# A change to a kernel

A Trainium2 kernel in raw Bass. Each change is traced through the code before it is run; then its result is given, and at the end why.

## The inputs

From the reference program:

~~~python
D_MODEL = 1024
BATCH = 1
SEQ = 512
DEPTH = 1
SSM_WIDTH = D_MODEL // 2
ATTN_WIDTH = D_MODEL - SSM_WIDTH
SSM_GROUP = 16
SSM_GROUPS = SSM_WIDTH // SSM_GROUP
SSM_STATE = 64
DT_MIN = 1e-3
DT_MAX = 1e-1
DA_HEADS = 4
DA_VDIM = ATTN_WIDTH // DA_HEADS
DA_QKDIM = DA_VDIM // 2
Q_BLOCK = 128
ROPE_THETA = 10000.0
MEM_LEN = 256
X_HEADS = 4
X_HEAD_DIM = D_MODEL // X_HEADS
N_EXPERTS = 64
TOP_K = 8
N_EXPERT_GROUPS = 8
TOPK_GROUPS = 4
D_EXPERT = D_MODEL // 4
D_SHARED = D_EXPERT
ROUTED_SCALE = 2.5
MOE_BLOCK = 128
EPS = 1e-6
kernel_name = "hybrid_s5_diffattn_moe_layer"
~~~

The reference program's inputs, by name, type and shape:

~~~text
x: float32 [1, 512, 1024]
mem: float32 [1, 256, 1024]
positions: int32 [1, 512]
g_mix: float32 [1, 1024]
w_in: float32 [1, 1024, 2048]
a_re: float32 [1, 32, 64]
a_im: float32 [1, 32, 64]
log_dt: float32 [1, 32]
b_re: float32 [1, 32, 64, 16]
b_im: float32 [1, 32, 64, 16]
c_re: float32 [1, 32, 16, 64]
c_im: float32 [1, 32, 16, 64]
d_skip: float32 [1, 512]
w_glu: float32 [1, 512, 512]
g_ssm_out: float32 [1, 512]
lam_q1: float32 [1, 64]
lam_k1: float32 [1, 64]
lam_q2: float32 [1, 64]
lam_k2: float32 [1, 64]
g_sub: float32 [1, 128]
w_out: float32 [1, 1024, 1024]
g_x: float32 [1, 1024]
g_mem: float32 [1, 1024]
wq_x: float32 [1, 1024, 1024]
wk_x: float32 [1, 1024, 1024]
wv_x: float32 [1, 1024, 1024]
wo_x: float32 [1, 1024, 1024]
g_ffn: float32 [1, 1024]
w_router: float32 [1, 1024, 64]
router_bias: float32 [1, 64]
w_gate: float32 [1, 64, 1024, 256]
w_up: float32 [1, 64, 1024, 256]
w_down: float32 [1, 64, 256, 1024]
ws_gate: float32 [1, 1024, 256]
ws_up: float32 [1, 1024, 256]
ws_down: float32 [1, 256, 1024]
g_final: float32 [1024]
~~~

## The kernel

This version passes the check below. Parts that the changes do not touch are left out, as marked.

~~~python
import math
from contextlib import ExitStack
import numpy as np
import concourse.bass as bass
from concourse import mybir
ALU = mybir.AluOpType
ACT = mybir.ActivationFunctionType
AX = mybir.AxisListType
F32 = mybir.dt.float32
I32 = mybir.dt.int32
U32 = mybir.dt.uint32
P = 128
D = 1024
S = 512
NT = S // P
# ... lines 16 to 26 left out
DE = 256
# ... lines 28 to 41 left out
C_ID, C_ONE, C_CAUSAL, C_FREQ, C_SLOT, C_BEFORE, C_FOLD, C_KEY, C_EPS = 0, 128, 192, 320, 352, 356, 420, 484, 485
# ... lines 43 to 135 left out
def hybrid_layer(nc, t, consts, out):
    ctx = ExitStack()
    def sb(name, shape, dt=F32):
        return ctx.enter_context(nc.sbuf_tensor(name, shape, dt))
    def sem(name):
        return ctx.enter_context(nc.semaphore(name))
    h = sb("h", [P, NT, D])
    tok = sb("tok", [P, NT * D])
    act_t = sb("act_t", [P, NC_D * S])
    z = sb("z", [P, NT * 2048])
    dw = sb("dw", [P, 3, 2048])
    ring = sb("ring", [P, 4, 6144])
    cst = sb("cst", [P, NCONST])
    pcol = sb("pcol", [P, NROWS])
    gcat = sb("gcat", [P, NC_D])
    st = sb("st", [P, 96])
    ti = sb("ti", [P, 8], I32)
    ps = ctx.enter_context(nc.psum_tensor("ps", [P, 8, 512], F32))
    tok3 = tok[:].rearrange("p (i d) -> p i d", i=NT)
    at3 = act_t[:].rearrange("p (c n) -> p c n", c=NC_D)
    z3 = z[:].rearrange("p (i d) -> p i d", i=NT)
    ringf = ring[:].rearrange("p a b -> p (a b)")
    ident = cst[:, C_ID:C_ID + P]
    ones = cst[:, C_ONE:C_ONE + NE]
    fold = cst[:, C_FOLD:C_FOLD + NE]
    causal = cst[:, C_CAUSAL:C_CAUSAL + P]
    def view(base, off, *dims):
        n = int(np.prod(dims))
        v = base[:, off:off + n]
        names = "abcd"[:len(dims)]
        if len(dims) == 1:
            return v
        return v.rearrange("p (%s) -> p %s" % (" ".join(names), " ".join(names)),
                           **{k: d for k, d in zip(names, dims)})
    K = 256
    bp = view(ringf, 0, 2, NPR, P)
    cab = [view(ringf, 16 * K, NPR, 2, P), view(ringf, 32 * K, NPR, 2, P)]
    toep = view(ringf, 48 * K, G, P)
    t1 = view(ringf, 64 * K, 2048)
    sx = [view(ringf, 64 * K, NPR, NCH), view(ringf, 68 * K, NPR, NCH)]
    ya = ringf[:, 72 * K:80 * K]
    small = view(ya, 0, 8, 256)
    braw, bbar = [small[:, 0, :], small[:, 1, :]], [small[:, 2, :], small[:, 3, :]]
    ccol = [small[:, 4, :], small[:, 5, :]]
    cz = [small[:, 0:2, :], small[:, 6:8, :]]
    craw = [small[:, 6, :], small[:, 7, :]]
    kvx = ringf[:, 80 * K:96 * K]
    prow = kvx[0:96, 4096 - P:4096]
    ab = [view(kvx, 0, 2048), view(kvx, 8 * K, 2048)]
    un2 = kvx[0:NCH, :]
    tr = [view(kvx, 0, NPR, NCH), view(kvx, 4 * K, NPR, NCH)]
    magt = view(kvx, 8 * K, NPR, NCH)
    tr2 = view(kvx, 12 * K, NPR, NCH)
    un = tok[0:NCH, :].rearrange("p (s d) -> p s d", s=CH)
    ut = view(act_t, 0, G, NCH)
    rot = [view(act_t, 8 * K, NPR, NCH), view(act_t, 12 * K, NPR, NCH)]
    angles = [view(ringf, 8 * K, NPR, NCH), view(ringf, 12 * K, NPR, NCH)]
    LATE_BANKS = (6, 7, 0, 1)
    un_y = tok[:, 0:2048].rearrange("p (s d) -> p s d", s=CH)
    y3 = view(ringf, 48 * K, NT, SW)
    qt = view(ringf, 0, HEADS, S)
    kt = view(ringf, 8 * K, HEADS, S)
    wt = view(act_t, 0, 2, NT, P)
    gl = [view(ringf, (16 + i * 8) * K, NT, SW) for i in range(4)]
    ygt = view(ringf, 64 * K, 4, S)
    dsk = z3[:, 0, SW:2 * SW]
    mem_junk = view(ringf, 8 * K, 2, D)
    memt = view(ya, 0, NC_D, MEM)
    kx = view(kvx, 0, NC_D, MEM)
    vx = view(kvx, 8 * K, 2, D)
    qx = view(z, 0, NC_D, S)
    pt = view(z, 16 * K, 8, S)
    pcr = view(ya, 0, 2, 4, MEM)
    st2 = sb("st2", [P, 64])
    rs_x, rs_q, rs_m = st2[:, 44:48], st2[:, 48:52], st2[:, 52:56]
    csl = sb("csl", [P, max(2 * NT * DQ // 2, NLATE + NE)])
    csn = csl[:, 0:2 * NT * DQ // 2].rearrange("p (t i f) -> p t i f", t=2, i=NT)
    rsc = view(ringf, 0, 512)
    sm = sb("sm", [P, 24, 16])
    pw = sb("pw", [P, 2, 9, 16])
    pup = view(ringf, 4 * K, 2, 8, 16)
    tg = nc.dram_tensor("normed_tokens", (S, D), F32, kind="Internal").ap()
    yr = nc.dram_tensor("expert_rows", (S * TOPK, D), F32, kind="Internal").ap()
    tvd = nc.dram_tensor("slot_values", (NE, S), F32, kind="Internal").ap()
    blocks = []
    def half_blocks(name, ncb):
        w = t[name][0]
        for cb in range(ncb):
            for hf in range(2):
                src = w[hf * 512:(hf + 1) * 512, cb * 512:(cb + 1) * 512].rearrange("(c p) n -> p c n", p=P)
                blocks.append((name, cb, hf, [(lambda v: v.rearrange("p (c n) -> p c n", c=4), src)]))
    half_blocks("w_in", 4)
    blocks.append(("mem", 0, 0, [(lambda v: v.rearrange("p (m d) -> p m d", m=2),
                                  t["mem"][0].rearrange("(m p) d -> p m d", p=P))]))
    half_blocks("wk_x", 2)
    half_blocks("wv_x", 2)
    blocks.append(("w_glu", 0, 0, [(lambda v: v.rearrange("p (c n) -> p c n", c=4),
                                    t["w_glu"][0].rearrange("(c p) n -> p c n", p=P))]))
    for part, rows in enumerate((slice(SW, D), slice(0, SW))):
        for cb in range(2):
            src = t["w_out"][0][rows, cb * 512:(cb + 1) * 512].rearrange("(c p) n -> p c n", p=P)
            blocks.append(("w_out", part, cb, [(lambda v: v.rearrange("p (c n) -> p c n", c=4), src)]))
    half_blocks("wq_x", 2)
    half_blocks("wo_x", 2)
    for hf in range(2):
        blocks.append(("ws_gu", 0, hf, [
            (lambda v, j=j: v.rearrange("p (c j n) -> p c j n", c=4, j=2)[:, :, j, :],
             t[nm][0][hf * 512:(hf + 1) * 512, :].rearrange("(c p) n -> p c n", p=P))
            for j, nm in enumerate(("ws_gate", "ws_up"))]))
    blocks.append(("ws_down", 0, 0, [(lambda v: v.rearrange("p (c n) -> p c n", c=2),
                                      t["ws_down"][0].rearrange("(c p) n -> p c n", p=P))]))
    index = {b[:3]: i for i, b in enumerate(blocks)}
    dw_loaded = [sem(f"dw_loaded{i}") for i in range(3)]
    dw_target, run = [], [0, 0, 0]
    for i, b in enumerate(blocks):
# ... lines 251 to 346 left out
    s_orde = sem("row_order_by_token_evac")
# ... lines 348 to 353 left out
    s_tab = sem("slot_tables_ready")
    s_sh = sem("shared_filled")
    s_shs = sem("shared_silu_ready")
    s_shh = sem("shared_hidden_ready")
    s_sht = sem("shared_turned")
    s_she = sem("shared_turned_evac")
# ... lines 360 to 363 left out
    s_tvc = sem("slot_values_copied")
# ... lines 365 to 385 left out
    for name, cb, hf, _ in blocks:
# ... lines 387 to 405 left out
    sha = view(tok, 0, NT, DE)
    shat = view(tok, D, 2, S)
# ... lines 408 to 416 left out
    keys, above, earlier = smf[0:NE, 128:192], smf[0:NE, 192:256], smf[0:NE, 0:NE]
# ... lines 418 to 460 left out
        after = [x for x in range(NE) if LAST_ROUND[x] > r]
# ... lines 462 to 491 left out
    def _(sp):
        sp.dma_start(cst[:], consts[:, 0:NCONST]).then_inc(s_x[0], 16)
        for hf in range(2):
            cols = slice(hf * 512, (hf + 1) * 512)
            sp.dma_start(h[:, :, cols], t["x"][0].rearrange("(i p) d -> p i d", p=P)[:, :, cols]).then_inc(s_x[hf], 16)
# ... lines 497 to 558 left out
        sp.wait_ge(s_tvc, 2)
# ... lines 560 to 563 left out
        sp.wait_ge(s_tab, 1)
# ... lines 565 to 616 left out
        for i in range(NT):
            for n in range(2):
                cols = slice(n * 512, (n + 1) * 512)
                sp.wait_ge(s_fin, 2 * i + n + 1)
                sp.dma_start(out[0, i * P:(i + 1) * P, cols], h[:, i, cols]).then_inc(s_out, 16)
        sp.wait_ge(s_out, 16 * 2 * NT)
    @block.tensor
    def _(pe):
        def turn(done, n_tok, src, waits, chunks=range(NC_D)):
            for c in chunks:
                for i in range(n_tok):
                    for s, v in waits(c, i):
                        pe.wait_ge(s, v)
                    ins = pe.transpose(ps[:, c, i * P:(i + 1) * P], src[:, i, c * P:(c + 1) * P], ident)
# ... lines 631 to 661 left out
        pe.transpose(ps[:, 7, 0:NROWS], prow[0:NROWS, :], ident[0:NROWS, 0:NROWS]).then_inc(s_pc, 1)
# ... lines 663 to 669 left out
        for cb in range(4):
            if cb == 0:
                waits = []
            elif cb == 1:
                pe.wait_ge(s_par, 16 * 17)
                for ri in range(2):
                    for kk in range(2):
                        ins = pe.transpose(ps[:, 7, (ri * 2 + kk) * P:(ri * 2 + kk + 1) * P],
                                           craw[ri][:, kk * P:(kk + 1) * P], ident)
# ... lines 679 to 705 left out
        for n in range(8):
# ... lines 707 to 711 left out
            for k in range(4 * q, 4 * q + 4):
                ins = pe.transpose(ps[:, (n + 2) % 8, (k % 4) * P:(k % 4 + 1) * P], ab[ri][:, k * P:(k + 1) * P], ident)
# ... lines 714 to 716 left out
        for b in range(4):
            for c in (2 * b, 2 * b + 1):
                for m in range(2):
                    ins = pe.transpose(ps[:, 2 + b, (c % 2) * MEM + m * P:(c % 2) * MEM + (m + 1) * P],
                                       memn[:, m, c * P:(c + 1) * P], ident)
            ins.then_inc(s_mt, 1)
        pe.wait_ge(s_un2, 1)
        for g in range(G):
# ... lines 725 to 728 left out
            ins = pe.transpose(ps[:, LATE_BANKS[g // 8], (g % 8) * NCH:(g % 8 + 1) * NCH], un2[:, g * P:(g + 1) * P],
                               ident[0:NCH, 0:NCH])
# ... lines 731 to 740 left out
        for w in range(2):
            for hd in range(HEADS):
# ... lines 743 to 746 left out
                for i in range(NT):
                    ins = pe.transpose(ps[:, 2 + hd, i * P:(i + 1) * P],
                                       z3[:, i, SW * (1 + w) + hd * P:SW * (1 + w) + (hd + 1) * P], ident)
# ... lines 750 to 793 left out
        def scores(u):
# ... lines 795 to 797 left out
            for m in range(2):
                rows = slice(m * DQ, (m + 1) * DQ)
# ... lines 800 to 802 left out
        def turn_weights(u):
# ... lines 804 to 807 left out
            for j in range(i + 1):
                ins = pe.transpose(ps[:, 4 + u % 2, j * P:(j + 1) * P],
                                   z3[:, 2 * (u % 2), 2 * SW + j * P:2 * SW + (j + 1) * P], ident)
# ... lines 811 to 833 left out
        def turn_gelu(c):
# ... lines 835 to 839 left out
            for i in range(NT):
                ins = pe.transpose(ps[:, 7, i * P:(i + 1) * P], gl[0][:, i, c * P:(c + 1) * P], ident)
# ... lines 842 to 856 left out
        def turn_half(bank0, src, ready):
            for c in range(4):
                for i in range(NT):
                    if c == 0:
                        pe.wait_ge(ready, i + 1)
                    ins = pe.transpose(ps[:, bank0 + c, i * P:(i + 1) * P], src[:, i, c * P:(c + 1) * P], ident)
                ins.then_inc(s_tf, 1)
        def out_part(part, cb, bank0, bank_waits=()):
# ... lines 865 to 881 left out
        for cb in range(2):
# ... lines 883 to 893 left out
        def cross_turn(i):
            pe.wait_ge(s_w, NU + i + 1)
            for q in range(8):
                ins = pe.transpose(ps[:, 2 * i + q // 4, (q % 4) * P:(q % 4 + 1) * P],
                                   pcr[:, i % 2, q // 2, (q % 2) * P:(q % 2 + 1) * P], ident)
                if q % 4 == 3:
                    ins.then_inc(s_wtf, 1)
        def cross_out(half, heads):
            cols = slice(half * 256, (half + 1) * 256)
            pe.wait_ge(s_wte, NU + 4 * (half + 1))
            for hd in heads:
                for b in range(2):
                    for m in range(2):
                        ins = pe.matmul(ps[:, 4 * half + hd, b * 256:(b + 1) * 256],
                                        vx[:, m, hd * 256 + b * P:hd * 256 + (b + 1) * P], pt[:, 2 * hd + m, cols],
# ... lines 909 to 918 left out
        cross_turn(3)
        cross_out(0, range(2, 4))
        cross_out(1, range(4))
        for cb in range(2):
            dense([("wo_x", cb, 0), ("wo_x", cb, 1)], 4 * cb, NT, tokens_lhs, weight_rhs, s_wox,
                  bank_waits=[[(s_coea, 2), (s_coev, 2)], [], [(s_coea, 4), (s_coev, 4)], []] if cb == 0 else ())
        turn(s_tf, NT, h, lambda c, i: [(s_h2, c + 4)] if c % 4 == 0 and i == 0 else [])
        pe.wait_ge(s_tea, 16)
        pe.wait_ge(s_tev, 16)
        pe.wait_ge(s_rt, 16 * 4)
        for c in range(NC_D):
            rows = slice((c % 2) * NE, (c % 2 + 1) * NE)
            ins = pe.matmul(ps[rows, 1, :], wr[:, c, :], at3[:, c, :], start=(c < 2), stop=(c >= NC_D - 2))
        ins.then_inc(s_lg, 1)
        def logits():
            pe.wait_ge(s_sgm, 1)
            for i in range(NT):
                ins = pe.matmul(ps[:, 0, i * NE:(i + 1) * NE], half_logits[:, i * P:(i + 1) * P], fold,
                                start=True, stop=True)
            ins.then_inc(s_lg, 1)
        def slot_values():
            pe.wait_ge(s_cnt, 1)
            for i in range(NT):
                ins = pe.matmul(ps[0:NE, 0, 0:NE], ones, scr[:, 3, i * NE:(i + 1) * NE],
                                start=(i == 0), stop=(i == NT - 1))
            for i in range(NT):
                ins = pe.matmul(ps[0:NE, 0, NE:NE + 1], scr[:, 3, i * NE:(i + 1) * NE], ones[:, 0:1],
                                start=(i == 0), stop=(i == NT - 1))
            ins.then_inc(s_cntf, 1)
            pe.wait_ge(s_cnt, 2)
            for i in range(NT):
                ins = pe.transpose(ps[0:NE, 1, i * P:(i + 1) * P], scr[:, 7, i * NE:(i + 1) * NE], ident)
            ins.then_inc(s_vt, 1)
        def row_order():
            pe.wait_ge(s_cnt, 3)
            pe.matmul(ps[0:NE, 2, :], earlier, tv[0:NE, :], start=True, stop=True).then_inc(s_cntf, 1)
            for i in range(NT):
                ins = pe.matmul(ps[:, 3, i * NE:(i + 1) * NE], tv[0:NE, i * P:(i + 1) * P], earlier,
                                start=True, stop=True)
            ins.then_inc(s_ord, 1)
        def expert_ids():
            pe.wait_ge(s_cnti, 1)
            pe.matmul(ps[0:1, 0, 2 * NE:2 * NE + TO_LOW], exp_of[0:NE, 0:1], place[:, 0:TO_LOW], start=True, stop=True)
            pe.matmul(ps[0:1, 0, 2 * NE + TO_LOW:3 * NE], exp_of[0:NE, 0:1], place[:, 2 * NR + FROM_HIGH:3 * NR],
                      start=True, stop=True).then_inc(s_srf, 1)
        def tables(bank, *columns):
            for span in columns:
                for q, k, lo, hi in table_spans(span):
                    ins = pe.matmul(ps[q * QW:(q + 1) * QW, bank, lo:hi], ts_[0:NE, k * QW:(k + 1) * QW],
                                    place[:, q * NR + lo:q * NR + hi], start=True, stop=True)
            ins.then_inc(s_srf, 1)
        def low_tables():
            pe.wait_ge(s_srt, 1)
            tables(0, (FROM_HIGH, TO_LOW))
# ... lines 973 to 983 stand in the diff
            pe.wait_ge(xg_ld[r % 4], 16 * (r // 4 + 1))
# ... lines 985 to 1001 stand in the diff
                                    start=(c == 0), stop=(c == 1))
                ins.then_inc(s_shd, 1)
        pe.wait_ge(s_srt, 2)
        tables(3, (0, FROM_HIGH), (TO_LOW, NR))
        def down(j, waits):
            for s, v in waits:
                pe.wait_ge(s, v)
            for n in range(2):
                for c in range(2):
                    ins = pe.matmul(ps[:, 5 + n, :], htt[j % 2][:, c, :], ring_wd(j)[:, c, n * 512:(n + 1) * 512],
                                    start=(c == 0), stop=(c == 1))
            ins.then_inc(e_y, 1)
        def column_tiles(r):
            kind, xs, _ = UNITS[r]
            width = {"F": P, "G": P, "H": 2 * QW, "M": 2 * QW, "T": QW, "U": QW}[kind]
            return [(slice(n * width, (n + 1) * width), xs[n * width // QW]) for n in range(P // width)]
        def round_gate_up(r):
            for x in range(NE):
                if FIRST_ROUND[x] == r:
                    pe.wait_ge(ring_gu[BUF[x]], 32 * NTH[x])
            pe.wait_ge(e_xt, r + 1)
            if r == 1:
                pe.wait_ge(s_tab, 3)
            for c in range(NC_D):
                for rows, x in column_tiles(r):
                    ins = pe.matmul(ps[rows, 2 + r % 2, :], xtt[r % 2][:, c, rows], ring_wgu(BUF[x])[:, :, c, :],
                                    start=(c == 0), stop=(c == NC_D - 1))
            ins.then_inc(e_gu, 1)
        def round_down(r):
            for x in range(NE):
                if FIRST_ROUND[x] == r:
                    pe.wait_ge(ring_dn[BUF[x]], 16 * NTH[x])
            pe.wait_ge(e_hte, r + 1)
            if r:
                pe.wait_ge(e_ye, r)
            else:
                pe.wait_ge(s_h3, 2 * NT)
            for n in range(2):
                for c in range(2):
                    for rows, x in column_tiles(r):
                        ins = pe.matmul(ps[rows, 5 + n, :], htt[r % 2][:, c, rows],
                                        ring_wd(BUF[x])[:, c, n * 512:(n + 1) * 512], start=(c == 0), stop=(c == 1))
            ins.then_inc(e_y, 1)
        def turn_hidden(r):
            pe.wait_ge(e_hid, r + 1)
            if r == 0:
                pe.wait_ge(s_h3, NT + 1)
            for c in range(2):
                ins = pe.transpose(ps[:, 4, c * P:(c + 1) * P], hid[r % 2][:, c:DE:2], ident)
            ins.then_inc(e_ht, 1)
        def expert(e, j, it, held, first=False, last=False):
            pe.wait_ge(ring_gu[j], it * 32 + 32 * (held + 1))
            pe.wait_ge(e_xt, e + 1)
            for c in range(NC_D):
# ... lines 1056 to 1058 left out
            if not last:
                pe.wait_ge(xg_ld[(j + 1) % 4], it * 16 + 16 * (NR // 4 + 1 + (j + 1) // 4))
                for c in range(NC_D):
                    ins = pe.transpose(ps[:, c // 4, (c % 4) * P:(c % 4 + 1) * P],
                                       xg[(j + 1) % 4][:, c:D:NC_D], ident)
# ... lines 1064 to 1068 left out
            for c in range(2):
                ins = pe.transpose(ps[:, 4, c * P:(c + 1) * P], hid[j % 2][:, c:DE:2], ident)
            ins.then_inc(e_ht, 1)
        def one_pass(p):
            base, itb = p * NE + NR, p * (NE // 4)
            pe.wait_ge(xg_ld[0], p * (4 * NE) + 16 * (NR // 4 + 1))
            for c in range(NC_D):
                ins = pe.transpose(ps[:, c // 4, (c % 4) * P:(c % 4 + 1) * P], xg[0][:, c:D:NC_D], ident)
# ... lines 1077 to 1085 left out
        for r in range(NR):
            round_gate_up(r)
            if r + 1 < NR:
                turn_tokens(r + 1)
# ... lines 1090 to 1093 left out
        def sum_right_halves(loads, rounds):
            for i in range(NT):
                pe.matmul(ps[:, i, :], ident, h[:, i, 512:D], start=True, stop=False)
# ... lines 1097 to 1116 left out
        with pe.Else():
            with pe.Fori(0, PASSES) as p:
                pe.wait_ge(s_srt, p + 3)
                pe.sem_inc(s_pc, 1)
                pe.transpose(ps[:, 0, 0:NE], pass_ts[0:NE, :], ident[0:NE, 0:NE]).then_inc(s_srf, 1)
                pe.wait_ge(s_tab, p + 4)
# ... lines 1123 to 1125 left out
    def _(act):
# ... lines 1127 to 1140 left out
        def turned(first, gain, n_tok, dst):
            for c in range(0, NC_D, 2):
                act.wait_ge(s_tf, first + c + 1)
                if gain is None:
                    act.activation(dst[:, c, :], ps[:, c, 0:n_tok], ACT.Copy).then_inc(s_tea, 1)
                else:
                    act.activation(dst[:, c, :], ps[:, c, 0:n_tok], ACT.Copy, scale=gain[:, c:c + 1]).then_inc(s_tea, 1)
# ... lines 1148 to 1156 left out
        link(act.activation(pcol[:], ps[:, 7, 0:NROWS], ACT.Copy))
        act.activation(gcat[:, 0:4], pcol[:, R_GSSM:R_GSSM + 4], ACT.Copy).then_inc(s_pce, 1)
        turned(0, pcol[:, R_GMIX:R_GMIX + 8], S, at3)
        squares(0, NT, h, tok3, D, [[(s_x[0], 32), (s_x[1], 16)]] + [[]] * 3)
        roots(1, slice(0, NT), slice(8, 8 + NT))
# ... lines 1162 to 1172 left out
        for i in range(NT):
# ... lines 1174 to 1176 left out
            act.activation(z3[:, i, 0:SW], ps[:, i, :], ACT.Copy, scale=rs_x[:, i:i + 1]).then_inc(s_zu, 1)
        act.wait_ge(s_pc, 2)
        for ri in range(2):
            for kk in range(2):
                act.activation(ccol[ri][:, kk * P:(kk + 1) * P], ps[:, 7, (ri * 2 + kk) * P:(ri * 2 + kk + 1) * P],
                               ACT.Copy).then_inc(s_bce, 1)
        act.wait_ge(s_zero, 2)
        for ri in range(2):
            act.wait_ge(s_ca, ri + 1)
            src = (t1, ab[1])[ri]
            for a in range(2):
                rows = slice(a * NS, (a + 1) * NS)
                for q in range(2):
                    act.activation(cab[ri][rows, 8 * q:8 * q + 8, a, :],
                                   src[rows, q * 1024:(q + 1) * 1024].rearrange("p (k n) -> p k n", k=8),
                                   ACT.Copy).then_inc(s_cab, 1)
        squares(4, 2, memn, mem_junk, D, [[(dw_loaded[I_MEM % 3], dw_target[I_MEM])], []])
        roots(2, slice(4, 6), slice(12, 14))
        for i in range(NT):
            act.wait_ge(s_z, 12 + i + 1)
            act.activation(z3[:, i, 3 * SW:4 * SW], ps[:, 4 + i, :], ACT.Copy, scale=rs_x[:, i:i + 1]).then_inc(s_zu, 1)
        act.wait_ge(s_zero, 3)
        act.wait_ge(s_k, 1)
        for q in range(4):
            act.activation(toep_parts[q][0], toep_parts[q][1], ACT.Copy).then_inc(s_ke, 1)
        for k in range(4):
            act.wait_ge(s_abt, k + 1)
            act.activation(bp[:, 0, 4 * k:4 * k + 4, :], ps[:, 2 + k, :].rearrange("p (k n) -> p k n", k=4), ACT.Copy
# ... lines 1205 to 1207 left out
        act.activation(un2[:, 0:2048].rearrange("n (g s c) -> n s g c", g=16, s=CH),
                       un.rearrange("n s (g c) -> n s g c", g=G)[:, :, 0:16, :], ACT.Copy).then_inc(s_un2, 1)
        for q in range(4):
            act.wait_ge(s_ut, q + 1)
            act.activation(ut[:, 8 * q:8 * q + 8, :], ps[:, LATE_BANKS[q], :].rearrange("p (g n) -> p g n", g=8), ACT.Copy
                           ).then_inc(s_ute, 1)
        for c in range(NC_D):
            act.wait_ge(s_mt, c // 2 + 1)
            act.activation(memt[:, c, :], ps[:, 2 + c // 2, (c % 2) * MEM:(c % 2 + 1) * MEM], ACT.Copy,
                           scale=pcol[:, R_GMEM + c:R_GMEM + c + 1]).then_inc(s_mte, 1)
        for q in range(8):
# ... lines 1219 to 1221 left out
            act.activation((qt, kt)[q // 4][:, q % 4, :], ps[:, 2 + q % 4, :], ACT.Copy,
                           scale=(DQ ** -0.5, 1.0)[q // 4]).then_inc(s_qkta, 1)
        def mem_out(n, bank):
            act.wait_ge(s_kv, n + 1)
            if n < 8:
                act.activation(kx[:, n, :], ps[:, bank, 0:MEM], ACT.Copy).then_inc(s_kve, 1)
            else:
                cb, r = divmod(n - 8, 4)
                at = cb * 512 + (r % 2) * 256
                act.activation(vx[:, r // 2, at:at + 256], ps[:, bank, 0:256], ACT.Copy).then_inc(s_kve, 1)
# ... lines 1232 to 1234 left out
        for b in range(0, 4, 2):
            act.wait_ge(s_y, b + 1)
            act.activation(un_y.rearrange("n s (k c) -> n k s c", k=NPR)[:, 4 * b:4 * b + 4],
                           ps[:, 4 + b, :].rearrange("n (k s c) -> n k s c", k=4, s=CH), ACT.Copy).then_inc(s_yea, 1)
# ... lines 1239 to 1249 left out
        def outputs(i):
# ... lines 1251 to 1256 left out
            act.activation(tok3[:, i, SW:D], ps[:, 6, :], ACT.Copy).then_inc(s_oe, 1)
        exps(0)
        for u in range(NU):
# ... lines 1260 to 1275 left out
            act.activation(wt[:, u % 2, 0:u // HEADS + 1, :],
                           ps[:, 4 + u % 2, 0:n].rearrange("p (j q) -> p j q", q=P), ACT.Copy).then_inc(s_wte, 1)
            if 0 <= u - GELU_TURN_AT < 4:
                c = u - GELU_TURN_AT
                act.wait_ge(s_ygt, c + 1)
                act.activation(ygt[:, c, :], ps[:, 7, :], ACT.Copy, scale=0.5).then_inc(s_yge, 1)
        outputs(NT - 1)
        roots(3, slice(16, 32), slice(68, 84))
# ... lines 1284 to 1287 left out
        def turned_half(first, bank0, chunk0):
            for c in range(0, 4, 2):
                act.wait_ge(s_tf, first + c + 1)
                act.activation(at3[:, chunk0 + c, :], ps[:, bank0 + c, :], ACT.Copy, scale=gcat[:, chunk0 + c:chunk0 + c + 1]
                               ).then_inc(s_tea, 1)
        turned_half(8, 0, 4)
        squares(0, NT, gl[2], gl[3], SW, [[(s_y3, i + 1)] for i in range(NT)])
        turned_half(12, 4, 0)
        roots(4, slice(0, NT), slice(8, 8 + NT))
        turned(16, pcol[:, R_GX:R_GX + 8], S, at3)
        squares(0, NT, h, tok3, D, [[(s_h1, 16)]] + [[]] * 3)
        roots(5, slice(0, NT), slice(8, 8 + NT))
        for q in range(0, 8, 2):
            act.wait_ge(s_qx, q + 1)
            act.activation(qx[:, q, :], ps[:, q, :], ACT.Copy).then_inc(s_qxea, 1)
        def cross_exps(i):
            act.wait_ge(s_mx, NU + i + 1)
            if i >= 2:
                act.wait_ge(s_wtf, NU + 2 * (i - 1))
            for hd in range(4):
                act.activation(pcr[:, i % 2, hd, :], ps[:, 2 * i + hd // 2, (hd % 2) * MEM:(hd % 2 + 1) * MEM],
                               ACT.Exp, bias=st[:, 16 + 4 * (i % 2) + hd:17 + 4 * (i % 2) + hd], scale=rs_q[:, i:i + 1],
                               accum_out=st[:, 24 + 4 * (i % 2) + hd:25 + 4 * (i % 2) + hd]).then_inc(s_e, 1)
        def cross_turned(i):
            for q in range(2):
                act.wait_ge(s_wtf, NU + 2 * i + q + 1)
                act.activation(pt[:, 4 * q:4 * q + 4, i * P:(i + 1) * P],
                               ps[:, 2 * i + q, :].rearrange("p (q n) -> p q n", q=4), ACT.Copy).then_inc(s_wte, 1)
        cross_exps(0)
        cross_exps(1)
        cross_exps(2)
        cross_turned(0)
        cross_turned(1)
        cross_exps(3)
        cross_turned(2)
        cross_turned(3)
        for n in range(0, 8, 2):
            half, hd = divmod(n, 4)
            act.wait_ge(s_co, n + 1)
            act.activation(at3[:, 2 * hd:2 * hd + 2, half * 256:(half + 1) * 256],
                           ps[:, n, :].rearrange("p (q n) -> p q n", q=2), ACT.Copy).then_inc(s_coea, 1)
        act.activation(st2[:, 60:61], st2[:, 62:63], ACT.Sqrt)
        turned(24, pcol[:, R_GFFN:R_GFFN + 8], S, at3)
        squares(0, NT, h, tok3, D, [[(s_h2, 8)]] + [[]] * 3)
        act.wait_ge(s_sq, 18)
        act.activation(st[:, 8:8 + NT], st[:, 0:NT], ACT.Sqrt, scale=1.0 / D, bias=eps).then_inc(s_sd, 1)
        act.activation(st2[:, 61:62], st2[:, 62:63], ACT.Sigmoid)
        act.wait_ge(s_dev, 2)
        act.wait_ge(s_lg, 2)
        for i in range(NT):
            act.activation(scr[:, 0, i * NE:(i + 1) * NE], ps[:, 0, i * NE:(i + 1) * NE], ACT.Sigmoid,
                           scale=rs_m[:, i:i + 1]).then_inc(s_sgm, 1)
        for i in range(NT):
            act.activation(tp[:, i, :], h[:, i, :], ACT.Copy, scale=rs_m[:, i:i + 1]).then_inc(s_tp, 1)
        act.wait_ge(s_cnt, 3)
        act.activation(tvs, ps[0:NE, 1, :], ACT.Copy).then_inc(s_tvc, 1)
        for i in range(NT):
            act.wait_ge(s_sh, i + 1)
            act.activation(sha[:, i, :], ps[:, 4 + i, 0:DE], ACT.Silu, scale=rs_m[:, i:i + 1]).then_inc(s_shs, 1)
        act.wait_ge(s_ord, 1)
        act.wait_ge(s_cnti, 1)
# ... lines 1349 to 1357 stand in the diff
            if not first:
                down_out(e - 1, (j - 1) % 4)
        def down_out(e, j):
            act.wait_ge(e_y, e + 1)
            if not (isinstance(e, int) and e < 2):
                act.wait_ge(y_out[j % 2], scattered(e, j))
            act.activation(yo[j % 2], ps[:, 5:7, :].rearrange("p a b -> p (a b)"), ACT.Copy).then_inc(e_ye, 1)
        def moe_round(r):
            act.wait_ge(e_gu, r + 1)
            act.activation(slu[r % 2], ps[:, 2 + r % 2, 0:DE], ACT.Silu).then_inc(e_si, 1)
            if r:
                down_out(r - 1, (r - 1) % 4)
        def one_pass(p):
            base = p * NE + NR
            for j in range(4):
                expert(base + j, j, first=(j == 0))
            with act.Fori(1, NE // 4 - 1) as it:
                for j in range(4):
                    expert(it * 4 + base + j, j)
            for j in range(4):
                expert(base + (NE - 4 + j), j)
            down_out(base + (NE - 1), 3)
        act.wait_ge(s_tg, 16 * (NT + 1))
        act.wait_ge(s_cnti, 1)
        for r in range(NR):
            moe_round(r)
        down_out(NR - 1, (NR - 1) % 4)
        def norm_squares():
            act.wait_ge(s_gk, NT * TOPK + 1)
            for q in range(4):
                for i in range(NT):
                    for k in range(2):
                        act.activation(gate_diagonal(q, i, k), ident, ACT.Copy, scale=gate_of(q, i, k)).then_inc(s_dg, 1)
            act.activation(st2[:, 44:45], st2[:, 0:1], ACT.Sqrt)
            act.wait_ge(s_prs, 1)
            act.activation(gf, gf_spread, ACT.Copy).then_inc(s_dg, 1)
            for i in range(NT):
                act.wait_ge(s_red, i + 1)
                act.activation(tok3[:, i, 0:512], h[:, i, 0:512], ACT.Square, accum_out=st[:, i:i + 1]).then_inc(s_sq, 1)
                act.wait_ge(s_prs, 1 + i + 1)
                act.activation(tok3[:, i, 512:D], ps[:, i, :], ACT.Square, accum_out=st[:, 4 + i:5 + i]).then_inc(s_sq, 1)
                if i % 2:
                    roots(6 + i // 2, slice(i - 1, i + 1), slice(8 + i - 1, 8 + i + 1))
        with act.If(slots_needed(act) < 1):
            norm_squares()
        with act.Else():
            with act.Fori(0, PASSES) as p:
                one_pass(p)
            norm_squares()
    @block.vector
    def _(dve):
        steps, chain = [0], [s_dve]
        def link(ins):
            steps[0] += 1
# ... lines 1412 to 1520 left out
        for ri in range(2):
            for a in range(2):
                rows = slice(a * NS, (a + 1) * NS)
# ... lines 1524 to 1716 left out
        for cb in range(2):
# ... lines 1718 to 1832 left out
        dve.wait_ge(s_tvc, 1)
        sub(tvs, tvs, ps[0:NE, 2, :]).then_inc(s_tvc, 1)
        dve.wait_ge(s_tvc, 2)
        def shared_hidden(i):
            dve.wait_ge(s_shs, i + 1)
            dve.scalar_tensor_tensor(out=sha[:, i, :], in0=ps[:, 4 + i, DE:2 * DE], scalar=rs_m[:, i:i + 1],
                                     in1=sha[:, i, :], op0=ALU.mult, op1=ALU.mult).then_inc(s_shh, 1)
        def slot_table(link, tv, ts_, values, between={}):
            for q in range(SLOTS // 8):
                k, row = divmod(q, 4)
                eight = ts_[0:NE, k * QW + row:(k + 1) * QW:4]
                filled = eight if q % 2 == 0 else ts_[0:NE, k * QW + row + QW - 4:k * QW + row - 1:-4]
                left = tv[0:NE, :] if q else values
                link(dve.max(out=filled, in_=left))
                if between and q == 0:
                    dve.wait_ge(s_ord, 1)
                if between and q == SLOTS // 16 - 1:
                    dve.sem_inc(s_srt, 1)
                ins = dve.match_replace(out=tv[0:NE, :], in_to_replace=eight,
                                        in_values=left, imm_value=0.0)
                if q < SLOTS // 8 - 1:
                    link(ins)
                    for step in between.get(q, ()):
                        step()
            ins.then_inc(s_srt, 1)
        def addresses(link, row_of, bank, *columns):
            for lo, hi in columns:
                ins = dve.tensor_scalar(row_of[:, lo:hi], ps[:, bank, lo:hi], -1.0, float(S * TOPK), ALU.mult, ALU.add)
            link(ins)
            for lo, hi in columns:
                ins = dve.tensor_copy(tabs[:, 1, lo:hi], row_of[:, lo:hi])
            link(ins)
            for lo, hi in columns:
                ins = dve.tensor_scalar(tabs[:, 0, lo:hi], tabs[:, 1, lo:hi], 3, None, ALU.logical_shift_right)
            ins.then_inc(s_tab, 1)
        def expert_numbers():
            dve.wait_ge(s_srf, 1)
            dve.tensor_copy(eid[:], ps[0:1, 0, 2 * NE:3 * NE]).then_inc(s_tab, 1)
        def low_addresses():
            dve.wait_ge(s_srf, 2)
            addresses(link, row_of, 0, (FROM_HIGH, TO_LOW))
        def shared_out(n):
            cb, i = divmod(n, NT)
            hh = h[:, i, cb * 512:(cb + 1) * 512]
            dve.wait_ge(s_shd, n + 1)
            add(hh, hh, ps[:, 4 + i, :]).then_inc(s_h3, 1)
        def turned_slots(r):
            dve.wait_ge(e_xtr, r + 1)
            mul(xtt[r % 2], ps[:, 0:2, :].rearrange("p a (c n) -> p (a c) n", c=4), gain[:].unsqueeze(2).to_broadcast([P, NC_D, P])
                ).then_inc(e_xt, 1)
        def first_slots():
            dve.wait_ge(s_tg, 16 * (NT + 1))
            turned_slots(0)
        part = lambda step, n: lambda: step(n)
        slot_table(link, tv, ts_, tvs, between={
            2: [expert_numbers], 4: [part(shared_hidden, 0)], 6: [part(shared_hidden, 1)],
# ... lines 1889 to 1897 stand in the diff
            dve.wait_ge(e_xtr, e + 1)
            mul(xtt[j % 2], ps[:, 0:2, :].rearrange("p a (c n) -> p (a c) n", c=4), gain[:].unsqueeze(2).to_broadcast([P, NC_D, P])
                ).then_inc(e_xt, 1)
        def expert(e, j, last=False):
            dve.wait_ge(e_si, e + 1)
            mul(hid[j % 2], slu[j % 2], ps[:, 2 + j % 2, DE:2 * DE]).then_inc(e_hid, 1)
            if not last:
                slots_out(e + 1, (j + 1) % 4)
            dve.wait_ge(e_ht, e + 1)
            dve.tensor_copy(htt[j % 2], ps[:, 4, 0:DE].rearrange("p (c n) -> p c n", c=2)).then_inc(e_hte, 1)
        def round_gates(r):
            if r == 0:
                dve.wait_ge(s_orde, 1)
                link(dve.reciprocal(st2[:, 4:8], st2[:, 0:NT]))
            if r < NT * TOPK:
                i, k = divmod(r, TOPK)
                if r:
                    dve.wait_ge(s_gk, r)
                link(dve.scalar_tensor_tensor(out=chosen, in0=order[i], scalar=float(k), in1=gates3[:, i, :],
                                              op0=ALU.is_equal, op1=ALU.mult))
                dve.tensor_reduce(row_gate[:, r:r + 1], chosen, AX.X, ALU.add).then_inc(s_gk, 1)
            elif r == NT * TOPK:
                dve.wait_ge(s_gk, NT * TOPK)
                g3 = row_gate.rearrange("p (i k) -> p i k", i=NT)
                link(dve.tensor_scalar(row_gate, row_gate, 2.5, None, ALU.mult))
                mul(g3, g3, st2[:, 4:8].unsqueeze(2).to_broadcast([P, NT, TOPK])).then_inc(s_gk, 1)
        def moe_round(r):
            dve.wait_ge(e_si, r + 1)
            mul(hid[r % 2], slu[r % 2], ps[:, 2 + r % 2, DE:2 * DE]).then_inc(e_hid, 1)
            if r + 1 < NR:
                turned_slots(r + 1)
                round_gates(r + 1)
            dve.wait_ge(e_ht, r + 1)
            dve.tensor_copy(htt[r % 2], ps[:, 4, 0:DE].rearrange("p (c n) -> p c n", c=2)).then_inc(e_hte, 1)
        LINKS = 2 * (2 * (SLOTS // 8) - 1 + 2)
        def pass_table(p):
            before, n = steps[0], [0]
            def link_in_pass(ins):
                n[0] += 2
                ins.then_inc(s_dve, 1)
                dve.wait_ge(s_dve, p * LINKS + (before + n[0] - 1))
                dve.sem_inc(s_dve, 1)
            slot_table(link_in_pass, pass_tv, pass_ts, pass_tv[0:NE, :])
            dve.wait_ge(s_srf, p + 4)
            dve.wait_ge(s_idx, p * (2 * NE) + 2 * NR)
            addresses(link_in_pass, pass_row_of, 0, (0, NE))
            assert n[0] == LINKS
        def one_pass(p):
            base = p * NE + NR
            slots_out(base, 0)
            for j in range(4):
                expert(base + j, j)
            with dve.Fori(1, NE // 4 - 1) as it:
                for j in range(4):
# ... lines 1952 to 1954 left out
        def add_rows(q, i, loads, cols):
            n = LOADED[q][i]
            dve.wait_ge(s_yl[n], 16 * OF_LOAD[n] * (loads if q < 2 else 1))
            for k in range(2):
                link(dve.scalar_tensor_tensor(out=h[:, i, cols], in0=row_pair(q, i)[:, k, cols], scalar=gate_of(q, i, k),
                                              in1=h[:, i, cols], op0=ALU.mult, op1=ALU.add))
# ... lines 1961 to 1966 left out
        def scale(i):
            dve.wait_ge(s_dg, 2 * NT * 4 + 1)
            for n in range(2):
                cols = slice(n * 512, (n + 1) * 512)
                dve.scalar_tensor_tensor(out=h[:, i, cols], in0=ps[:, i, :] if n else h[:, i, cols], scalar=st2[:, i:i + 1],
                                         in1=gf[:, cols], op0=ALU.mult, op1=ALU.mult).then_inc(s_fin, 1)
# ... lines 1973 to 1980 left out
        def sum_and_finish(loads):
            dve.wait_ge(s_gk, NT * TOPK + 1)
            for q in range(3):
                for i in range(NT):
                    add_rows(q, i, loads, slice(0, 512))
# ... lines 1986 to 2016 left out
    def _(pool):
# ... lines 2018 to 2023 left out
                             else tabs[:, which, bass.ds(col, 1)]).then_inc(s_pool, 1)
            pool.wait_ge(s_pool, n)
            pool.sem_inc(s_idx, 1)
        def gather(j, col, n):
            index_of(j, 0, col, n)
            pool.indirect_dma_start(xg[j], None, tg, bass.IndirectOffsetOnAxis(ap=ixb[:, j:j + 1], axis=0),
                                    bounds_check=last_token, oob_is_err=False).then_inc(xg_ld[j], 16)
        def expert(e, j, col, tail=False):
            if not tail:
                pool.wait_ge(e_xtr, e + 1)
                pool.sem_inc(s_zero, 1)
                gather(j, col + 4, e * 2 + 5)
            pool.wait_ge(e_ye, e + 1)
            pool.sem_inc(s_zero, 1)
            index_of(4 + j % 2, 1, col, e * 2 + (5 - j if tail else 6))
            pool.indirect_dma_start(yr, bass.IndirectOffsetOnAxis(ap=ixb[:, 4 + j % 2:5 + j % 2], axis=0), yo[j % 2],
                                    None, bounds_check=last_row, oob_is_err=False).then_inc(y_out[j % 2], 16)
        def round_index(b, which, r, n):
            index_of(b, which, COL[r], n)
        used = [0]
        def round_gather(r):
            used[0] += 1
            round_index(r % 4, 0, r, used[0])
            pool.indirect_dma_start(xg[r % 4], None, tg, bass.IndirectOffsetOnAxis(ap=ixb[:, r % 4:r % 4 + 1], axis=0),
                                    bounds_check=last_token, oob_is_err=False).then_inc(xg_ld[r % 4], 16)
        def round_scatter(r):
            pool.wait_ge(e_ye, r + 1)
            used[0] += 1
            b = 4 + r % 2
            round_index(b, 1, r, used[0])
            pool.indirect_dma_start(yr, bass.IndirectOffsetOnAxis(ap=ixb[:, b:b + 1], axis=0), yo[r % 2],
                                    None, bounds_check=last_row, oob_is_err=False).then_inc(y_out[r % 2], 16)
        def all_scattered(n):
            for b in range(2):
                pool.wait_ge(y_out[b], n * 8)
        def one_pass(p):
            base = p * NE + NR
            pool.wait_ge(e_xtr, base)
            pool.sem_inc(s_zero, 1)
            for b in range(4):
                gather(b, b, base * 2 + (1 + b))
            for j in range(4):
                expert(base + j, j, j)
            with pool.Fori(1, NE // 4 - 1) as it:
                for j in range(4):
                    expert(it * 4 + base + j, j, it * 4 + j)
            for j in range(4):
                expert(base + (NE - 4 + j), j, NE - 4 + j, tail=True)
            all_scattered(base + NE)
        pool.wait_ge(s_sh, 4)
        pool.wait_ge(s_sq, 18)
        pool.memset(xg[0], 0.0).then_inc(s_zero, 1)
        pool.wait_ge(s_tg, 16 * (NT + 1))
        pool.wait_ge(s_shh, 1)
        pool.memset(xg[1], 0.0).then_inc(s_zero, 1)
# ... lines 2079 to 2085 stand in the diff
        pool.wait_ge(s_tab, 3)
        round_gather(1)
        pool.wait_ge(s_shd, 8)
        pool.memset(xg[3], 0.0).then_inc(s_zero, 1)
        pool.wait_ge(s_zero, 7)
        round_gather(3)
        for r in range(NR):
            if r + 4 < NR:
                pool.wait_ge(e_xtr, r + 1)
                round_gather(r + 4)
            round_scatter(r)
        pool.wait_ge(s_cnti, 1)
        with needs_passes(pool):
            all_scattered(NR)
            with pool.Fori(0, PASSES) as p:
                pool.wait_ge(s_tab, p + 4)
                pool.sem_inc(s_zero, 1)
                one_pass(p)
            pool.sem_inc(s_rows, 1)
    ctx.close()
def kernel(**inputs):
    import concourse.bacc as bacc
    from concourse.bass_utils import run_bass_kernel_spmd
    nc = bacc.Bacc("TRN2", target_bir_lowering=False, num_devices=1)
    arrays, tensors = {}, {}
    for name in INPUTS:
        a = np.ascontiguousarray(inputs[name])
        arrays[f"in_{name}"] = a
        tensors[name] = nc.dram_tensor(f"in_{name}", a.shape, mybir.dt.from_np(a.dtype), kind="ExternalInput").ap()
    arrays["in_consts"] = shape_constants()
    consts = nc.dram_tensor("in_consts", (P, NCONST + NLATE), F32, kind="ExternalInput").ap()
    out = nc.dram_tensor("out_0", (1, S, D), F32, kind="ExternalOutput").ap()
    hybrid_layer(nc, tensors, consts, out)
    r = run_bass_kernel_spmd(nc, [arrays], core_ids=[0])
    return r.results[0]["out_0"]
~~~

## The check

Each version is built for the chip and then run in the instruction-level simulator with its race detector on. The run must end, and the outputs must be finite and agree with the reference within bounds. A version can fail by a data race, a semaphore race, a deadlock, NaN or inf, wrong values, a read of memory that it has not written, or a refusal by the build. The simulator fills memory that was never written with NaN and refuses most reads of bytes that still belong to an earlier tile.

## Change 1, to the kernel above

~~~diff
--- before.py
+++ after.py
@@ -973,11 +973,10 @@
         dense([("ws_gu", 0, 0), ("ws_gu", 0, 1)], 4, NT, tokens_lhs, weight_rhs, s_sh,
               inserted={(0, 0, 1): logits, (0, 3, 0): slot_values, (0, 3, 2): row_order, (1, 0, 0): expert_ids,
                         (1, 3, 2): low_tables})
-        pe.wait_ge(s_shh, NT)
-        for c in range(2):
-            if c == 1:
-                pe.wait_ge(s_orde, 1)
-            for i in range(NT):
+        pe.wait_ge(s_orde, 1)
+        for i in range(NT):
+            pe.wait_ge(s_shh, i + 1)
+            for c in range(2):
                 ins = pe.transpose(ps[:, 2 + c, i * P:(i + 1) * P], sha[:, i, c * P:(c + 1) * P], ident)
             ins.then_inc(s_sht, 1)
         def turn_tokens(r):
@@ -985,17 +984,18 @@
             for c in range(NC_D):
                 ins = pe.transpose(ps[:, c // 4, (c % 4) * P:(c % 4 + 1) * P], xg[r % 4][:, c:D:NC_D], ident)
             ins.then_inc(e_xtr, 1)
-        pe.wait_ge(s_she, 2)
         i_dn = index[("ws_down", 0, 0)]
         pe.wait_ge(dw_loaded[i_dn % 3], dw_target[i_dn])
         for cb in range(2):
-            if cb == 1:
-                pe.wait_ge(s_tab, 2)
-                pe.wait_ge(s_tvc, 2)
-                turn_tokens(0)
             for i in range(NT):
-                if cb == 1:
+                if cb == 0:
+                    pe.wait_ge(s_she, i + 1)
+                else:
                     pe.wait_ge(s_h3, i + 1)
+                if cb == 1 and i == NT - 1:
+                    pe.wait_ge(s_tab, 2)
+                    pe.wait_ge(s_tvc, 2)
+                    turn_tokens(0)
                 for c in range(2):
                     ins = pe.matmul(ps[:, 4 + i, :], shat[:, c, i * P:(i + 1) * P],
                                     dw[:, i_dn % 3, c * D + cb * 512:c * D + (cb + 1) * 512],
@@ -1349,9 +1349,10 @@
         for i in range(NT):
             ins = act.activation(order[i], ps[:, 3, i * NE:(i + 1) * NE], ACT.Copy)
         ins.then_inc(s_orde, 1)
-        for c in range(2):
-            act.wait_ge(s_sht, c + 1)
-            act.activation(shat[:, c, :], ps[:, 2 + c, :], ACT.Copy).then_inc(s_she, 1)
+        for i in range(NT):
+            cols = slice(i * P, (i + 1) * P)
+            act.wait_ge(s_sht, i + 1)
+            act.activation(shat[:, :, cols], ps[:, 2:4, cols], ACT.Copy).then_inc(s_she, 1)
         def expert(e, j, first=False):
             act.wait_ge(e_gu, e + 1)
             act.activation(slu[j % 2], ps[:, 2 + j % 2, 0:DE], ACT.Silu).then_inc(e_si, 1)
@@ -1889,9 +1890,10 @@
             8: [part(shared_hidden, 2), low_addresses], 9: [part(shared_hidden, 3)],
             11: [lambda: dve.wait_ge(s_tp, NT), part(shared_out, 0)], 12: [part(shared_out, 1)], 13: [part(shared_out, 2)],
             14: [part(shared_out, 3)]})
+        for n in range(NT, 2 * NT - 1):
+            shared_out(n)
         first_slots()
-        for n in range(NT, 2 * NT):
-            shared_out(n)
+        shared_out(2 * NT - 1)
         dve.wait_ge(s_srf, 3)
         addresses(link, row_of, 3, (0, FROM_HIGH), (TO_LOW, NR))
         def slots_out(e, j):
@@ -2079,7 +2081,7 @@
         pool.wait_ge(s_zero, 5)
         pool.wait_ge(s_tab, 2)
         round_gather(0)
-        pool.wait_ge(s_sht, 2)
+        pool.wait_ge(s_sht, NT)
         pool.memset(xg[2], 0.0).then_inc(s_zero, 1)
         pool.wait_ge(s_zero, 6)
         round_gather(2)
~~~

### Trace

1. The diff, in order.
 - PE hunk 1: the wait for `s_shh` NT becomes one wait per token block. `s_orde` is now awaited before all transposes. The loop nest turns from c-outer to i-outer, so each i writes columns i*128..i*128+127 of banks 2 and 3. `s_sht` rises to 4 instead of 2.
 - PE hunk 2: the wait `s_she` 2 becomes `s_she` i+1 inside cb 0. `turn_tokens(0)` with its waits `s_tab` 2 and `s_tvc` 2 moves from before cb 1 to its block i = 3.
 - ACT hunk: four copies of `ps[:, 2:4, cols]` into `shat[:, :, cols]`, where there were two copies of one bank each.
 - DVE hunk: `shared_out(4..6)`, then `first_slots()`, then `shared_out(7)`.
 - Pool hunk: the wait `s_sht` 2 becomes `s_sht` NT = 4 before the memset of `xg[2]`.

2. Earlier owners of banks 2 and 3. `row_order` writes `ps[0:NE, 2, :]` and all of bank 3. DVE reads bank 2 in `sub(tvs, tvs, ps[0:NE, 2, :])`, then executes `dve.wait_ge(s_tvc, 2)`, and `shared_hidden(0)` stands after that on the same queue. So `s_shh` at 1 implies that the bank 2 read is complete. ACT reads bank 3 into `order[i]`; the last of these raises `s_orde`, now awaited before i = 0. ACT's Silu reads touch banks 4 to 7 only. The first write into each bank is therefore clear of the old readers.

3. Source of the transposes. `sha[:, i, :]` is written by Silu and then by `scalar_tensor_tensor`, which increments `s_shh`. Block i is read after `s_shh` i+1. Trip 0 needs 1, trip 3 needs 4, and all increments come from DVE in order. The source data are ready.

4. Shapes of the new ACT copy. Output `shat[:, :, cols]` is 128 x 2 x 128 from `view(tok, D, 2, S)`; input `ps[:, 2:4, cols]` is 128 x 2 x 128 in fp32, with a step of 512 elements between banks. The Trainium skill's advanced-details page says trn2 can read several PSUM banks with one instruction, and `down_out` already reads `ps[:, 5:7, :]` on ACT. The operand is legal.

5. Does anything keep PE's block i+1 apart from ACT's read of block i? By hand:
 - i = 0: PE writes bank 2 columns 0..127 and bank 3 columns 0..127; the second transpose raises `s_sht` to 1. ACT's `act.wait_ge(s_sht, i + 1)` passes and it reads both banks, columns 0..127.
 - i = 1: PE's only wait is `s_shh` 2, raised by DVE. Then it writes columns 128..255 of banks 2 and 3. No wait on `s_she` stands before this write; the first `s_she` wait is in the cb 0 matmul loop, after all eight transposes.
 - i = 2 and 3 repeat this, at columns 256..383 and 384..511.

 Thus ACT's read of block 0 and PE's write of block 1 are in the same two banks and all four quadrants, with no order between them. The bytes are disjoint, but the Trainium skill's PSUM page says that different engines on one bank and quadrant at once raise `PSUM_COLLISION`, disjoint columns included, and that colliding reads mostly return wrong data.

6. Could the `s_shh` waits space the accesses in practice? `shared_hidden(0)` and `(1)` run in slot-table rounds 4 and 6. The first `s_srt` increment comes in round `SLOTS // 16 - 1`. SLOTS is not printed; the between table needs rounds up to 14 to exist, so SLOTS // 8 is at least 15, and SLOTS = 128 would put that increment in round 7, after both. `low_tables` waits for `s_srt` 1 and is inserted inside the dense loop before these transposes. With that value `s_shh` is already at least 2 when PE reaches i = 0, so PE runs block 1 directly behind block 0 while ACT reads block 0. Even with another SLOTS, `s_shh` is DVE progress and never says that ACT finished.

7. The removed order, for comparison: c = 0 filled bank 2 for all four i, raised `s_sht` to 1, and PE moved to bank 3 while ACT read bank 2. ACT read bank 3 only after c = 1 ended. Each bank had one engine at a time. The new nest loses that property.

8. cb 0. Matmul i reads `shat[:, c, i*128..]` after `s_she` i+1, so its operand is written. Its bank 4+i was last read by Silu and `shared_hidden(i)`, both covered by `s_shh` up to 4. No fault here. All four `s_she` waits also precede `tables(3, ...)`, so bank 3 is free for that write.

9. Does the moved `turn_tokens(0)` close a cycle? PE in cb 1 needs `s_h3` 1, 2, 3 for i = 0..2, given by `shared_out(0..2)` within the slot table. It emits `s_shd` 5, 6, 7, consumed by `shared_out(4..6)`. At i = 3 it needs `s_h3` 4, `s_tab` 2 from `low_addresses` in round 8, and `xg_ld[0]` 16 from Pool's `round_gather(0)`, which stands before Pool's new `s_sht` wait. Then `e_xtr` 1 lets `first_slots` run, PE emits `s_shd` 8, and DVE runs `shared_out(7)`. No wait refers backward, so there is no deadlock.

10. Banks 0 and 1 for `turn_tokens(0)`: `s_tab` 2 covers the low address read in bank 0. `s_tvc` 2 follows ACT's bank 1 copy, which raised it to 1. The same waits moved with the call.

11. Later waits on `s_h3`: `turn_hidden(0)` needs NT + 1 and `round_down(0)` needs 2*NT = 8; DVE still gives 8 in all, in the same i order. Pool's `s_sht` 4 means all transposes finished, a direct restatement of the old 2 of 2. The semaphores each keep one incrementing engine in these lines, so no count is ambiguous.

12. Weighing. Deadlock, shapes and semaphore counts come out clean. The fault met first is in step 5: PE writes into banks 2 and 3 while ACT may still be reading another block of those banks, with no semaphore between. It is unordered on every schedule, and step 6 makes actual overlap likely. The remaining doubt is whether the check treats disjoint columns of one bank as a conflict. The forecast is a PSUM bank conflict between PE and ACT.

Verdict before the run: it fails with a data race (chance of passing: 22 in 100).

### Result

The version failed with a data race.

~~~text
PsumBankConflict: PSUM bank conflict (core 0): Activation READ(ps) and the earlier PE WRITE(ps) both use PSUM bank 2, partitions 0-31, and nothing orders them: the earlier instruction is PE instruction #1229 and engine Activation is only synchronized with PE instructions through #1226.
Prior Instruction I-3609 :  PE Matmult wait:S[shared_hidden_ready]>=3 out=[dt.float32@ps_set+1280:[[4096, 128], [1, 128]]] in=[dt.float32@cst_set:[[486, 128], [1, 128]], dt.float32@tok_set+512:[[4096, 128], [1, 128]]] start_tensor_calc=True stop_tensor_calc=True is_transpose=True tile_size=(128, 128) tile_position=(0, 0) 
Current Instruction I-6737 : ACT Activation wait:S[shared_turned]>=1 out=[dt.float32@tok_set+1024:[[4096, 128], [512, 2], [1, 128]]] in=[dt.float32@ps_set+1024:[[4096, 128], [512, 2], [1, 128]], 0, 1, 0] func=ActivationFunctionType.Copy  update:S[shared_turned_evac]++1
~~~

## Trying a fix

Step 5 found it: after the i-outer nest, ACT's shat copy, waiting `shared_turned` >= 1 (I-6737), spans bank 2 at ps+1024 while PE transpose #1229 (I-3609, `shared_hidden_ready` >= 3, ps+1280) writes block 2. Giving each block its own bank, 4 + i, already freed by `s_shh` i + 1, cures it.

~~~diff
--- before.py
+++ after.py
@@ -978,5 +978,5 @@
             pe.wait_ge(s_shh, i + 1)
             for c in range(2):
-                ins = pe.transpose(ps[:, 2 + c, i * P:(i + 1) * P], sha[:, i, c * P:(c + 1) * P], ident)
+                ins = pe.transpose(ps[:, 4 + i, c * P:(c + 1) * P], sha[:, i, c * P:(c + 1) * P], ident)
             ins.then_inc(s_sht, 1)
         def turn_tokens(r):
@@ -1353,5 +1353,5 @@
             cols = slice(i * P, (i + 1) * P)
             act.wait_ge(s_sht, i + 1)
-            act.activation(shat[:, :, cols], ps[:, 2:4, cols], ACT.Copy).then_inc(s_she, 1)
+            act.activation(shat[:, :, cols], ps[:, 4 + i, 0:2 * P].rearrange("p (c n) -> p c n", c=2), ACT.Copy).then_inc(s_she, 1)
         def expert(e, j, first=False):
             act.wait_ge(e_gu, e + 1)
~~~

Silu and `shared_hidden(i)` finish with bank 4 + i before `s_shh` reaches i + 1. PE then writes both transposes there, ACT reads them after `s_sht` i + 1, and the cb 0 matmul overwrites the bank only after `s_she` i + 1. Counts stay at four, and the kept `s_orde` wait still guards bank 3 for `tables(3, ...)`. The remaining risk is a second fault in the moved `turn_tokens(0)` or in overlays defined in left-out lines; a pass is likely. Chance of passing: 86 in 100.

The patched version passed the check.

The run confirms that the two patched lines clear the conflict and that no second fault shows in the check; the patched version was not run on a chip. The patch cures the fault: a block's transposes, copy and cb 0 matmul take bank 4 + i in turn, by waits already printed. It adds no wait and keeps every block-wise step. The early `s_orde` wait could likely go, since the `s_she` waits also cover bank 3; no run tested that.

## Why change 1 failed

The deciding rule, in the message and on the Trainium skill's PSUM page, goes by bank and quadrant, so disjoint columns do not help. The first kernel filled all of bank 2 before `s_sht` 1, then moved to bank 3. A chip would be harmed if the accesses overlap: that page measures a TensorE write against a ScalarE read colliding at disjoint columns too, with mostly wrong data read.

The trace in hindsight. The forecast was right. Step 5 decided it, and it holds. It worked through block 1; the message names block 2, which the same step covers with "i = 2 and 3 repeat this".

Step 2 is false in "all of bank 3": `row_order` writes four blocks of NE = 64 columns there, columns 0 to 255; the order it draws from `s_orde` stands. Step 11's "one incrementing engine" does not extend to `s_tvc`, whose wait also moved: ACT raises it to 1 and DVE to 2, but DVE waits for 1 first, so the count is still clear.

Step 8 already held the fact that the patched version uses: bank 4 + i has no reader left once `s_shh` covers block i. The result settles step 12's doubt: disjoint columns of one bank do count as a conflict.

To carry over. When a loop nest is turned so that a consumer engine drains PSUM per block, check that no quadrant of a bank is still being written by TensorE while an earlier block in that quadrant and bank is read: disjoint columns do not help, and unless the reader waits for TensorE's last write there, the writer needs another bank, another quadrant or an order behind the read, such as a wait on the reader's semaphore.
